# A change to a kernel

A Trainium2 kernel in Tile. Each change is traced through the code before it is run; then its result is given, and at the end why.

## The inputs

From the reference program:

~~~python
D_MODEL = 1024
BATCH = 1
SEQ = 1024
DEPTH = 2
CHUNK = 64
SB_HEADS = 8
SB_HEAD_DIM = D_MODEL // 16
SB_WIDTH = SB_HEADS * SB_HEAD_DIM
SB_BLOCK = 128
HG_HEAD_DIM = D_MODEL // 8
HG_HEADS = 4
HG_WIDTH = HG_HEADS * HG_HEAD_DIM
HG_CHUNK = CHUNK // 4
MIX_WIDTH = SB_WIDTH + HG_WIDTH
IN_WIDTH = 3 * SB_WIDTH + 4 * HG_WIDTH
SPLIT_POINTS = (SB_WIDTH, 2 * SB_WIDTH, 3 * SB_WIDTH,
                3 * SB_WIDTH + HG_WIDTH, 3 * SB_WIDTH + 2 * HG_WIDTH,
                3 * SB_WIDTH + 3 * HG_WIDTH)
CONV_WIDTH = 31
D_FF = 4 * D_MODEL
N_AB = (DEPTH + 1) // 2
N_CONV = DEPTH // 2
RMS_EPS = 1e-6
LN_EPS = 1e-5
kernel_name = "hybrid_stickbreak_hgrn2_conformer_trunk"
_first_inputs = setup_inputs
_narrow_inputs = setup_inputs
~~~

The reference program's inputs, by name, type and shape:

~~~text
x: float32 [1, 1024, 1024]
norm_mix_g: float32 [2, 1024]
norm_ffn_g: float32 [2, 1024]
w_in_ab: float32 [1, 1024, 3584]
w_out_ab: float32 [1, 1024, 1024]
hg_lb_logits: float32 [3, 512]
hg_norm_g: float32 [1, 4, 128]
conv_w_glu: float32 [1, 1024, 2048]
conv_b_glu: float32 [1, 2048]
conv_w_dw: float32 [1, 31, 1024]
conv_b_dw: float32 [1, 1024]
conv_ln_g: float32 [1, 1024]
conv_ln_b: float32 [1, 1024]
conv_w_pw: float32 [1, 1024, 1024]
conv_b_pw: float32 [1, 1024]
w_ff1: float32 [2, 1024, 4096]
w_ff2: float32 [2, 4096, 1024]
final_norm_g: float32 [1024]
~~~

## The kernel

This version passes the check below.

~~~python
from contextlib import ExitStack
import concourse.bass as bass
import concourse.tile as tile
from concourse import mybir
from concourse.masks import make_identity
from concourse._compat import with_exitstack
F32 = mybir.dt.float32
F32R = mybir.dt.float32r
BF16 = mybir.dt.bfloat16
AF = mybir.ActivationFunctionType
ALU = mybir.AluOpType
PSUM = bass.MemoryType.PSUM
P = 128
D = 1024
T = 1024
H = 512
KT = D // P
FT = 32
NTAP = 31
HALO = NTAP - 1
STOP = False
PANELS = (
    "v0a qk0a v0b qk0b qk1a qk1b f0a q0a i0a f0b q0b i0b g0a g0b "
    "qk2a qk2b v1a v1b qk3a qk3b f1a f1b q1a q1b i1a i1b g1a g1b "
    "qk4a qk4b v2a v2b qk5a qk5b f2a f2b q2a q2b i2a i2b g2a g2b "
    "qk6a qk6b v3a v3b qk7a qk7b f3a f3b q3a q3b i3a i3b g3a g3b")
A_SPANS = [(4, 5.5, 8), (8, 9.5, 13), (17.5, 19, 22), (22, 23.5, 27), (31.5, 33, 36), (36, 37.5, 41), (46, 47, 51), (51, 53, 53)]
G_SPANS = [(9, 14), (12, 18), (25, 30), (28, 33), (39, 44), (42, 47), (53, 58)]
G31_SPAN = (0, 1)
GF = 8
PRIO = 400
V_MIX, V_FFN, V_LB, V_HGN = 0, 16, 32, 44
V_BGLU, V_DW, V_BDW, V_LNG, V_LNB, V_BPW, V_FIN = 48, 64, 312, 320, 328, 336, 344
NV = 352
@with_exitstack
def kernel_body(
    ctx: ExitStack,
    tc: tile.TileContext,
    xT: bass.AP,
    vecs: bass.AP,
    w_in: bass.AP,
    w_out: bass.AP,
    w_glu: bass.AP,
    w_pw: bass.AP,
    w_ff1: bass.AP,
    w_ff2: bass.AP,
    out: bass.AP,
):
    nc = tc.nc
    PE, ACT, DVE, POOL = nc.tensor, nc.scalar, nc.vector, nc.gpsimd
    const = ctx.enter_context(tc.tile_pool(name="const", bufs=1))
    wp = ctx.enter_context(tc.tile_pool(name="wp", bufs=3))
    up = ctx.enter_context(tc.tile_pool(name="up", bufs=16))
    hx = ctx.enter_context(tc.tile_pool(name="hx", bufs=2 * KT))
    tp = ctx.enter_context(tc.tile_pool(name="tp", bufs=2))
    pm = ctx.enter_context(tc.tile_pool(name="pm", bufs=2, space=PSUM))
    vec = const.tile([P, NV], F32, name="vec")
    nc.scalar.dma_start(vec, vecs)
    ident = const.tile([P, P], F32, name="ident")
    make_identity(nc, ident)
    ones = const.tile([P, P], F32, name="ones")
    DVE.memset(ones, 1.0)
    nhalf = const.tile([P, 4], F32, name="nhalf")
    POOL.memset(nhalf, -0.5)
    o_dram = [tc.dram_tile([P, T], F32, name=f"o_dram{i}") for i in range(KT)]
    def panel(src, n):
        raw = wp.tile([P, KT * P], F32, tag="wraw", name="wraw", bufs=2)
        nc.sync.dma_start(raw[:, :n], src)
        hl = wp.tile([P, 2, KT * P], F32R, tag="whl", name="whl")
        with tc.high_priority(offset=PRIO):
            ACT.activation(hl[:, 0, :n], raw[:, :n], AF.Copy)
            DVE.tensor_tensor(hl[:, 1, :n], raw[:, :n], hl[:, 0, :n].bitcast(F32), ALU.subtract)
        return hl
    def gemm(ps, hl, mov, koff=0, start=True, stop=True):
        n = len(mov)
        for k in range(n):
            c = slice((k + koff) * P, (k + koff + 1) * P)
            hi, lo = mov[k]
            PE.matmul(ps, hl[:, 0, c], hi, start=start and k == 0, stop=False)
            PE.matmul(ps, hl[:, 0, c], lo, start=False, stop=False)
            PE.matmul(ps, hl[:, 1, c], hi, start=False, stop=stop and k == n - 1)
    def stats(pool, tag, src, count, eps, dst):
        ps = pool.tile([P, H], F32, tag=tag, name="st")
        for c in range(4):
            PE.matmul(ps[:, 2 * c:2 * c + 2], src[:, c * P:(c + 1) * P], ones[:, 0:2],
                      start=True, stop=True, skip_group_check=True)
        m = tp.tile([P, 4], F32, tag="st_m", name="st_m")
        DVE.tensor_scalar(m, ps[:, 0:8:2], 1.0 / count, eps, ALU.mult, ALU.add)
        r = tp.tile([P, 4], F32, tag="st_r", name="st_r")
        POOL.tensor_tensor(r, m, nhalf, ALU.pow)
        t = tp.tile([P, 4], F32, tag="st_t", name="st_t")
        DVE.tensor_tensor(t, r, r, ALU.mult)
        DVE.tensor_tensor(t, t, m, ALU.mult)
        DVE.tensor_scalar(t, t, -0.5, 1.5, ALU.mult, ALU.add)
        DVE.tensor_tensor(r, r, t, ALU.mult)
        pb = pool.tile([P, H], F32, tag=tag, name="stb")
        for c in range(4):
            dg = tp.tile([P, P], F32, tag="st_dg", name="st_dg")
            DVE.tensor_scalar(dg, ident, r[:, c:c + 1], None, ALU.mult)
            PE.matmul(pb[:, c * P:(c + 1) * P], ones, dg, start=True, stop=True, skip_group_check=True)
        ACT.activation(dst, pb, AF.Copy)
    def colsum_sq(src, each=None):
        acc = tp.tile([P, H], F32, tag="acc", name="acc", bufs=1)
        for k in range(KT):
            x = src(k)
            if each is not None:
                each(k, x)
            if k == 0:
                ACT.activation(acc, x, AF.Square)
            else:
                sq = tp.tile([P, H], F32, tag="sq", name="sq")
                ACT.activation(sq, x, AF.Square)
                DVE.tensor_tensor(acc, acc, sq, ALU.add)
        return acc
    def split(t, x):
        ACT.activation(t[:, 0], x, AF.Copy)
        DVE.tensor_tensor(t[:, 1], x, t[:, 0].bitcast(F32), ALU.subtract)
    def utile(name):
        return up.tile([P, 2, H], F32R, tag="u", name=name)
    def parts(ts):
        return [(t[:, 0], t[:, 1]) for t in ts]
    def htile(name):
        return hx.tile([P, H], F32, tag="hx", name=name)
    def scaled(src, gcol, r):
        us = []
        for k in range(KT):
            t = tp.tile([P, H], F32, tag="sq", name="un")
            DVE.scalar_tensor_tensor(t, src(k), vec[:, gcol + k:gcol + k + 1], r, ALU.mult, ALU.mult)
            us.append(utile("u"))
            split(us[k], t)
        return parts(us)
    s1 = ctx.enter_context(ExitStack())
    wk = s1.enter_context(tc.tile_pool(name="wk", bufs=1))
    pz = s1.enter_context(tc.tile_pool(name="pz", bufs=2, space=PSUM))
    xs = [[htile("xk") for _ in range(KT)] for _ in range(2)]
    for hf in range(2):
        for k in range(KT):
            nc.sync.dma_start(xs[hf][k], xT[:, k, hf * H:(hf + 1) * H])
    us = []
    for k in range(KT):
        us.append(utile("u"))
        g = vec[:, V_MIX + k:V_MIX + k + 1]
        with tc.high_priority(offset=PRIO):
            ACT.activation(us[k][:, 0], xs[0][k], AF.Copy, scale=g)
            DVE.scalar_tensor_tensor(us[k][:, 1], xs[0][k], g, us[k][:, 0].bitcast(F32), ALU.mult, ALU.subtract)
    u0 = [parts(us), None]
    rm0 = wk.tile([P, H], F32, name="rm0")
    stats(pz, "tr", colsum_sq(lambda k: xs[0][k]), D, 1e-6, rm0)
    rm1 = wk.tile([P, H], F32, tag="ot", name="rm1", bufs=2)
    stats(pz, "tr", colsum_sq(lambda k: xs[1][k]), D, 1e-6, rm1)
    u0[1] = scaled(lambda k: xs[1][k], V_MIX, rm1)
    lg = vec[:, V_LB:V_LB + 12].rearrange("p (r h) -> p r h", r=3)
    lb = const.tile([P, 4], F32, name="lb")
    lbc = const.tile([P, 4], F32, name="lbc")
    mx = wk.tile([P, 4], F32, name="lbmx")
    ex = wk.tile([P, 3, 4], F32, name="lbex")
    DVE.tensor_tensor(mx, lg[:, 0], lg[:, 1], ALU.max)
    DVE.tensor_tensor(mx, mx, lg[:, 2], ALU.max)
    for r in range(3):
        DVE.tensor_tensor(ex[:, r], lg[:, r], mx, ALU.subtract)
    ACT.activation(ex, ex, AF.Exp)
    DVE.tensor_tensor(mx, ex[:, 0], ex[:, 1], ALU.add)
    DVE.tensor_tensor(mx, mx, ex[:, 2], ALU.add)
    DVE.reciprocal(mx, mx)
    DVE.tensor_tensor(lb, ex[:, 0], mx, ALU.mult)
    DVE.tensor_scalar(lbc, lb, -1.0, 1.0, ALU.mult, ALU.add)
    identb = wk.tile([P, P], BF16, name="identb")
    DVE.tensor_copy(identb, ident)
    negm = wk.tile([P, P], BF16, name="negm")
    POOL.memset(negm, 0.0)
    POOL.affine_select(negm, negm, pattern=[[-1, P]], compare_op=ALU.is_gt, fill=-1e30,
                       base=0, channel_multiplier=1)
    cmask = wk.tile([P, P], F32, name="cmask")
    POOL.memset(cmask, 1.0)
    POOL.affine_select(cmask, cmask, pattern=[[1, P]], compare_op=ALU.is_ge, fill=0.0,
                       base=0, channel_multiplier=-1)
    cm = cmask.rearrange("p (b s) -> p b s", s=32)
    POOL.affine_select(cm, cm, pattern=[[-32, 4], [0, 32]], compare_op=ALU.is_ge,
                       fill=0.0, base=0, channel_multiplier=1)
    N_QK, N_V, N_F, N_Q, N_I, N_G = 0, 8, 12, 16, 20, 24
    wl = {}
    def w_panel(n):
        if n not in wl:
            wl[n] = panel(w_in[n], D)
        return wl[n]
    def proj(n, hf, turn=False):
        ps = pm.tile([P, H], F32, tag="mm", name="mm")
        gemm(ps, w_panel(n), u0[hf])
        if hf and not turn:
            return ps
        raw = wk.tile([P, H], F32, tag="raw", name="raw", bufs=2)
        with tc.high_priority(offset=PRIO):
            if hf:
                ACT.activation(raw, ps, AF.Copy)
            else:
                DVE.tensor_tensor(raw, ps, rm0, ALU.mult)
            if turn:
                for c in range(4):
                    PE.transpose(ps[:, c * P:(c + 1) * P], raw[:, c * P:(c + 1) * P], ident)
                return ps.rearrange("p (c f) -> p c f", c=4)
        return raw
    kl = wk.tile([P, T], F32R, name="kl")
    qs, kd, vn, vh = {}, {}, {}, {}
    def v_proj(pr, hf):
        if hf == 0:
            vn[pr] = wk.tile([P, KT, P], F32, tag="vn", name="vn")
        pt = proj(N_V + pr, hf, turn=True)
        with tc.high_priority(offset=PRIO):
            ACT.activation(vn[pr][:, 4 * hf:4 * hf + 4], pt, AF.Copy)
    def qk_proj(hd, hf):
        if hf == 0:
            kd[hd] = wk.tile([P, T], F32R, tag="kd", name="kd", bufs=2)
        qs[hd, hf] = wk.tile([P, H], F32R, tag="qs", name="qs", bufs=3)
        a, b = (slice(0, 64), slice(64, 128)) if hd % 2 == 0 else (slice(64, 128), slice(0, 64))
        tk = slice(hf * H, (hf + 1) * H)
        ps = proj(N_QK + hd, hf)
        with tc.high_priority(offset=PRIO):
            ACT.activation(kd[hd][b, tk], ps[b], AF.Copy)
            ACT.activation(qs[hd, hf][a], ps[a], AF.Copy)
            DVE.tensor_tensor(kl[a, tk], ps[b], kd[hd][b, tk].bitcast(F32), ALU.subtract)
            DVE.tensor_tensor(qs[hd, hf][b], ps[a], qs[hd, hf][a].bitcast(F32), ALU.subtract)
        nc.gpsimd.dma_start(kd[hd][a, tk], kd[hd][b, tk])
    def v_split(hd, hf):
        h = hd % 2
        t = wk.tile([P, 4, P], F32R, tag=f"vh{hf}", name="vh", bufs=2 - hf)
        hi, lo = t[:, :, 64 * h:64 * h + 64], t[:, :, 64 - 64 * h:128 - 64 * h]
        src = vn[hd // 2][:, 4 * hf:4 * hf + 4, 64 * h:64 * h + 64]
        ACT.activation(hi, src, AF.Copy)
        DVE.tensor_tensor(lo, src, hi.bitcast(F32), ALU.subtract)
        vh[hd, hf] = t
    def attn(hd, hf):
        rows = slice(0, 64) if hd % 2 == 0 else slice(64, 128)
        other = slice(64, 128) if hd % 2 == 0 else slice(0, 64)
        live = {}
        def weights(i):
            nk = (i + 1) * P
            be = wk.tile([P, T], F32, tag="be", name="be", bufs=3)
            ke = wk.tile([P, T], F32, tag="ke", name="ke", bufs=2)
            q = slice((i % 4) * P, (i % 4 + 1) * P)
            for c0 in range(0, nk, H):
                w = min(H, nk - c0)
                z = pz.tile([P, H], F32, tag="z", name="z")
                PE.matmul(z[:, :w], qs[hd, hf][:, q], kd[hd][:, c0:c0 + w], start=True, stop=False)
                if c0 + w == nk:
                    PE.matmul(z[:, w - P:w], identb, negm, start=False, stop=False, skip_group_check=True)
                PE.matmul(z[:, :w], qs[hd, hf][rows, q], kl[rows, c0:c0 + w], start=False, stop=True)
                ACT.activation(ke[:, c0:c0 + w], z[:, :w], AF.Sigmoid, scale=-0.125)
                ACT.activation(be[:, c0:c0 + w], z[:, :w], AF.Sigmoid, scale=0.125)
            kr = ke[:, 0:nk][:, ::-1]
            DVE.tensor_tensor_scan(kr, kr, kr, 1.0, ALU.mult, ALU.min)
            DVE.tensor_tensor(be[:, 0:nk - 1], be[:, 0:nk - 1], ke[:, 1:nk], ALU.mult)
            live[i] = be
        def apply(g, nb, b0):
            qo = g * 256
            i0 = 4 * hf + 2 * g
            pt = pz.tile([P, H], F32, tag="tr", name="wtr")
            pairs = [(0, 0), (0, 1), (1, 0), (1, 1)]
            last = b0 == nb - 2
            if last:
                pairs.remove((1, 0))
            for x, (b, i) in enumerate(pairs):
                PE.transpose(pt[:, x * P:(x + 1) * P],
                             live[i0 + i][:, (b0 + b) * P:(b0 + b + 1) * P], ident)
            n = len(pairs) * P
            wt = wk.tile([P, 2, H], F32R, tag="wt", name="wt", bufs=2)
            ACT.activation(wt[:, 0, :n], pt[:, :n], AF.Copy)
            DVE.tensor_tensor(wt[:, 1, :n], pt[:, :n], wt[:, 0, :n].bitcast(F32), ALU.subtract)
            def mul(b, part, start, stop):
                o = P if last and b == 1 else 0
                PE.matmul(live["av"][:, qo + o:qo + 256], vh[hd, (b0 + b) // 4][:, (b0 + b) % 4, :],
                          wt[:, part, b * 256:b * 256 + 256 - o],
                          start=start, stop=stop, skip_group_check=not (start or stop))
            mul(0, 0, last, False)
            mul(1, 0, False, False)
            mul(1, 1, False, False)
            mul(0, 1, False, b0 == 0)
        def begin():
            if hf == 0:
                v_split(hd, 0)
                v_split(hd, 1)
            live["av"] = pz.tile([P, H], F32, tag="av", name="av")
        def end():
            ot = wk.tile([P, H], F32, tag="ot", name="ot", bufs=2)
            ACT.activation(ot[rows], live["av"][other], AF.Copy)
            DVE.tensor_tensor(ot[rows], live["av"][rows], ot[rows], ALU.add)
            nc.scalar.dma_start(o_dram[hd // 2][rows, hf * H:(hf + 1) * H], ot[rows])
        steps = [begin]
        for g in range(2):
            i0 = 4 * hf + 2 * g
            steps += [lambda i=i0: weights(i), lambda i=i0 + 1: weights(i)]
            steps += [lambda g=g, nb=i0 + 2, b0=b0: apply(g, nb, b0) for b0 in range(i0, -1, -2)]
        return steps + [end]
    two = lambda t: t.rearrange("p (b two) -> p b two", two=2)
    bc = lambda t, n, s: t.unsqueeze(2).broadcast_to([P, n, s])
    hin, carry = {}, {}
    def hg_proj(hd, what, hf):
        n = {"f": N_F, "q": N_Q, "i": N_I, "g": N_G}[what] + hd
        src = proj(n, hf, turn=what == "i")
        t = htile("h" + what)
        with tc.high_priority(offset=PRIO):
            if what == "f":
                ACT.activation(t, src, AF.Sigmoid)
                DVE.tensor_scalar(t, t, lbc[:, hd:hd + 1], lb[:, hd:hd + 1], ALU.mult, ALU.add)
            elif what == "q":
                ACT.activation(t, src, AF.Copy)
            elif what == "i":
                t = t.rearrange("p (c v) -> p c v", c=4)
                ACT.activation(t, src, AF.Copy)
            elif what == "g":
                ACT.activation(t, src, AF.Sigmoid)
                DVE.tensor_tensor(t, t, src, ALU.mult)
        hin[hd, what, hf] = t
    def hg(hd, hf, dst):
        L = {}
        def gates():
            ff, qd = hin[hd, "f", hf], hin[hd, "q", hf]
            pp = htile("hp")
            b16 = lambda t: t.rearrange("p (b s) -> p b s", s=16)
            POOL.memset(pp, 0.0)
            DVE.tensor_copy(b16(pp)[:, :, 0], b16(ff)[:, :, 0])
            DVE.memset(b16(ff)[:, :, 0], 0.0)
            DVE.tensor_tensor_scan(pp, ff, pp, 1.0, ALU.mult, ALU.add)
            tot = wk.tile([P, 32], F32, tag="tot", name="tot")
            DVE.tensor_copy(tot, b16(pp)[:, :, 15])
            DVE.tensor_tensor(qd, qd, pp, ALU.mult)
            DVE.tensor_copy(b16(ff)[:, :, 0], b16(pp)[:, :, 0])
            DVE.tensor_scalar(ff, ff, -1.0, 1.0, ALU.mult, ALU.add)
            DVE.reciprocal(pp, pp)
            L["rtot"] = wk.tile([P, 16], F32, tag="rtot", name="rtot")
            DVE.tensor_copy(L["rtot"], b16(pp)[:, 0::2, 15])
            DVE.tensor_tensor(ff, ff, pp, ALU.mult)
            L["tots"] = [tot]
            for lv in range(3):
                n = 16 >> lv
                x = wk.tile([P, n], F32, tag=f"tot{n}", name="tots")
                DVE.tensor_tensor(x, two(L["tots"][-1])[:, :, 0], two(L["tots"][-1])[:, :, 1], ALU.mult)
                L["tots"].append(x)
        def scores():
            ff, qd = hin[hd, "f", hf], hin[hd, "q", hf]
            z = pz.tile([P, 4, P], F32, tag="z", name="zs")
            for c in range(4):
                cc = slice(c * P, (c + 1) * P)
                PE.matmul(z[:, c], ff[:, cc], qd[:, cc], start=True, stop=True, skip_group_check=True)
            return z
        def level0():
            ff, qd, tot = hin[hd, "f", hf], hin[hd, "q", hf], L["tots"][0]
            b32 = lambda t: t.rearrange("p (b two s) -> p b two s", two=2, s=16)
            DVE.tensor_tensor(b32(qd)[:, :, 0], b32(qd)[:, :, 0], bc(L["rtot"], 16, 16), ALU.mult)
            DVE.tensor_tensor(b32(ff)[:, :, 0], b32(ff)[:, :, 0], bc(two(tot)[:, :, 0], 16, 16), ALU.mult)
            L["sT"] = tp.tile([P, H], F32, tag="acc", name="sT", bufs=1).rearrange("p (c q) -> p c q", c=4)
            z = scores()
            DVE.tensor_tensor(L["sT"], z, cmask.unsqueeze(1).broadcast_to([P, 4, P]), ALU.mult)
            w32 = lambda t: t.rearrange("p (b s) -> p b s", s=32)
            DVE.tensor_tensor(w32(qd), w32(qd), bc(two(tot)[:, :, 0], 16, 32), ALU.mult)
            DVE.tensor_tensor(w32(ff), w32(ff), bc(two(tot)[:, :, 1], 16, 32), ALU.mult)
        def level(lv):
            ff, qd, sT = hin[hd, "f", hf], hin[hd, "q", hf], L["sT"]
            s = 16 << lv
            z = scores()
            for b in range(0, P, 2 * s):
                ACT.activation(sT[b:b + s, :, b + s:b + 2 * s], z[b:b + s, :, b + s:b + 2 * s], AF.Copy)
            nb = H // (2 * s)
            qv = qd.rearrange("p (b two s) -> p b two s", two=2, s=s)
            kv = ff.rearrange("p (b two s) -> p b two s", two=2, s=s)
            tv = two(L["tots"][lv])
            DVE.tensor_tensor(qv[:, :, 1], qv[:, :, 1], bc(tv[:, :, 0], nb, s), ALU.mult)
            DVE.tensor_tensor(kv[:, :, 0], kv[:, :, 0], bc(tv[:, :, 1], nb, s), ALU.mult)
        def state():
            ff, iv = hin[hd, "f", hf], hin[hd, "i", hf]
            pt = pz.tile([P, 4, P], F32, tag="tr", name="ktr")
            for c in range(4):
                PE.transpose(pt[:, c], ff[:, c * P:(c + 1) * P], ident)
            kn = wk.tile([P, H], F32, tag="kn", name="kn").rearrange("p (c d) -> p c d", c=4)
            ACT.activation(kn, pt, AF.Copy)
            n = 4 if hf == 0 else 3
            kv = pz.tile([P, 4, P], F32, tag="tr", name="kv")
            for c in range(n):
                PE.matmul(kv[:, c], kn[:, c], iv[:, c], start=True, stop=True, skip_group_check=True)
            before = [carry.get(hd)]
            st = tp.tile([P, H], F32, tag="sq", name="state").rearrange("p (c v) -> p c v", c=4)
            for c in range(n):
                if c == 3:
                    carry[hd] = new = wk.tile([P, P], F32, tag="carry", name="carry")
                else:
                    new = st[:, c]
                if before[-1] is None:
                    DVE.tensor_copy(new, kv[:, c])
                else:
                    DVE.scalar_tensor_tensor(new, before[-1], L["tots"][3][:, c:c + 1], kv[:, c],
                                             ALU.mult, ALU.add)
                before.append(new)
            L["before"] = before
        def output():
            qd, iv, before = hin[hd, "q", hf], hin[hd, "i", hf], L["before"]
            av = pz.tile([P, 4, P], F32, tag="av", name="ho")
            for c in range(4):
                PE.matmul(av[:, c], iv[:, c], L["sT"][:, c], start=True, stop=before[c] is None)
                if before[c] is not None:
                    PE.matmul(av[:, c], before[c], qd[:, c * P:(c + 1) * P], start=False, stop=True)
            L["av"] = av.rearrange("p c q -> p (c q)")
            sq = tp.tile([P, H], F32, tag="sq", name="hsq")
            ACT.activation(sq, L["av"], AF.Square)
            L["rh"] = wk.tile([P, H], F32, tag="ot", name="hrh", bufs=2)
            stats(pz, "tr", sq, P, 1e-6, L["rh"])
        def finish():
            rh = L["rh"]
            DVE.scalar_tensor_tensor(rh, L["av"], vec[:, V_HGN + hd:V_HGN + hd + 1], rh, ALU.mult, ALU.mult)
            DVE.tensor_tensor(rh, rh, hin[hd, "g", hf], ALU.mult)
            dst(rh)
        return [gates, level0, lambda: level(1), lambda: level(2), state, output, finish]
    def spread(*spans):
        todo = [(a + (b - a) * (i + 0.5) / len(x), j, i) for j, (x, a, b) in enumerate(spans)
                for i in range(len(x))]
        for _, j, i in sorted(todo):
            spans[j][0][i]()
    ht = [[None] * KT, [None] * KT]
    def hs(hf):
        return lambda k: ht[hf][k]
    def o_out(k, hf):
        def put(t):
            nc.scalar.dma_start(o_dram[k][:, hf * H:(hf + 1) * H], t)
        return put
    def load_o(hf, ks):
        us = {}
        for k in ks:
            raw = wp.tile([P, KT * P], F32, tag="wraw", name="oraw", bufs=2)
            nc.scalar.dma_start(raw[:, :H], o_dram[k][:, hf * H:(hf + 1) * H])
            us[k] = utile("ou")
            split(us[k], raw[:, :H])
        return us
    def project(w, u, hf, bias=None):
        for n in range(KT):
            hl = panel(w[n], D)
            ps = pm.tile([P, H], F32, tag="mm", name="mm")
            gemm(ps, hl, u)
            d = hs(hf)(n)
            with tc.high_priority(offset=PRIO):
                if bias is None:
                    DVE.tensor_tensor(d, d, ps, ALU.add)
                else:
                    DVE.scalar_tensor_tensor(d, ps, vec[:, bias + n:bias + n + 1], d, ALU.add, ALU.add)
    def load_x(hf):
        for n in range(KT):
            ht[hf][n] = htile("ht")
            nc.scalar.dma_start(ht[hf][n], xT[:, n, hf * H:(hf + 1) * H])
    panels = []
    for name in PANELS.split():
        f, n, hf = name[:-2], int(name[-2]), "ab".index(name[-1])
        if f == "v":
            panels.append(lambda n=n, hf=hf: v_proj(n, hf))
        elif f == "qk":
            panels.append(lambda n=n, hf=hf: qk_proj(n, hf))
        else:
            panels.append(lambda f=f, n=n, hf=hf: hg_proj(n, f, hf))
    spans = [(panels, 0, len(panels))]
    for hd, (a, b, c) in enumerate(A_SPANS):
        spans += [(attn(hd, 0), a, b)] + ([(attn(hd, 1), b, c)] if hd < 7 else [])
    for n, (a, b) in enumerate(G_SPANS):
        spans.append((hg(n // 2, n % 2, o_out(4 + n // 2, n % 2)), a, b))
    spread(*spans)
    ou = []
    for hf in range(2):
        us = load_o(hf, (4, 5, 6, 0, 1, 2))
        if hf:
            us[7] = utile("ou")
            spread((attn(7, 1), 0, 1), (hg(3, 1, lambda x: split(us[7], x)), *G31_SPAN))
        load_x(hf)
        us.update(load_o(hf, (3,) if hf else (7, 3)))
        ou.append(parts([us[k] for k in range(KT)]))
        if hf == 0:
            project(w_out, ou[0], 0)
    s1.close()
    tq = ctx.enter_context(tc.tile_pool(name="tq", bufs=2))
    hid_p = ctx.enter_context(tc.tile_pool(name="hid", bufs=9))
    cv = ctx.enter_context(tc.tile_pool(name="cv", bufs=1))
    pm2 = ctx.enter_context(tc.tile_pool(name="pm2", bufs=1, space=PSUM))
    def mm():
        return pm2.tile([P, H], F32, tag="mm2", name="mm2", bufs=4)
    def rt():
        return tq.tile([P, H], F32, tag="rbc", name="rbc", bufs=2)
    def norm(hf, gcol):
        r = rt()
        stats(pm2, "st", colsum_sq(hs(hf)), D, 1e-6, r)
        return scaled(hs(hf), gcol, r)
    def mlp_norm(layer, hf):
        return norm(hf, V_FFN + 8 * layer)
    def mlp(layer, hf, u):
        for f0 in range(0, FT, GF):
            hid = []
            for f in range(f0, f0 + GF):
                hl = panel(w_ff1[layer, f], D)
                ps = mm()
                gemm(ps, hl, u)
                with tc.high_priority(offset=PRIO):
                    t = tq.tile([P, H], F32, tag="relu", name="relu")
                    ACT.activation(t, ps, AF.Relu)
                    hh = hid_p.tile([P, 2, H], F32R, tag="hid", name="hid")
                    ACT.activation(hh[:, 0], t, AF.Square)
                    s = tq.tile([P, H], F32, tag="sqr", name="sqr")
                    ACT.activation(s, t, AF.Square)
                    DVE.tensor_tensor(hh[:, 1], s, hh[:, 0].bitcast(F32), ALU.subtract)
                hid.append(hh)
                yield
            for n in range(KT):
                hl = panel(w_ff2[layer, n, :, f0 * P:(f0 + GF) * P], GF * P)
                ps = mm()
                gemm(ps, hl, parts(hid))
                d = hs(hf)(n)
                with tc.high_priority(offset=PRIO):
                    DVE.tensor_tensor(d, d, ps, ALU.add)
                yield
    halo = cv.tile([P, KT, HALO], F32, name="halo")
    def glu(hf, u, c):
        hl = panel(w_glu[KT + c], D)
        pg = pm.tile([P, H], F32, tag="mm", name="pg")
        gemm(pg, hl, u)
        hl = panel(w_glu[c], D)
        pa = pm.tile([P, H], F32, tag="mm", name="pa")
        gemm(pa, hl, u)
        a = cv.tile([P, HALO + H], F32, tag="ay", name="a", bufs=9)
        tg = tq.tile([P, H], F32, tag="tg", name="tg", bufs=1)
        with tc.high_priority(offset=PRIO):
            ACT.activation(tg, pg, AF.Sigmoid, bias=vec[:, V_BGLU + KT + c:V_BGLU + KT + c + 1])
            DVE.scalar_tensor_tensor(a[:, HALO:], pa, vec[:, V_BGLU + c:V_BGLU + c + 1], tg, ALU.add, ALU.mult)
            if hf == 0:
                POOL.memset(a[:, :HALO], 0.0)
                POOL.tensor_copy(halo[:, c], a[:, H:H + HALO])
            else:
                POOL.tensor_copy(a[:, :HALO], halo[:, c])
        return a
    def conv(a, c):
        y = cv.tile([P, HALO + H], F32, tag="ay", name="y", bufs=9)
        y = y[:, :H]
        w = lambda j: vec[:, V_DW + c * NTAP + j:V_DW + c * NTAP + j + 1]
        DVE.tensor_scalar(y, a[:, 0:H], w(0), vec[:, V_BDW + c:V_BDW + c + 1], ALU.mult, ALU.add)
        for j in range(1, NTAP):
            DVE.scalar_tensor_tensor(y, a[:, j:j + H], w(j), y, ALU.mult, ALU.add)
        return y
    def ln_silu(ys):
        acc = tp.tile([P, H], F32, tag="acc", name="lacc", bufs=1)
        DVE.tensor_tensor(acc, ys[0], ys[1], ALU.add)
        for c in range(2, KT):
            DVE.tensor_tensor(acc, acc, ys[c], ALU.add)
        ps = pm2.tile([P, H], F32, tag="st", name="mean")
        PE.matmul(ps, ones, acc, start=True, stop=True)
        mu = tp.tile([P, H], F32, tag="sq", name="mu")
        ACT.activation(mu, ps, AF.Copy, scale=1.0 / D)
        for c in range(KT):
            DVE.tensor_tensor(ys[c], ys[c], mu, ALU.subtract)
        r = rt()
        stats(pm2, "st", colsum_sq(lambda c: ys[c]), D, 1e-5, r)
        res = []
        for c in range(KT):
            DVE.tensor_tensor(ys[c], ys[c], r, ALU.mult)
            DVE.tensor_scalar(ys[c], ys[c], vec[:, V_LNG + c:V_LNG + c + 1],
                              vec[:, V_LNB + c:V_LNB + c + 1], ALU.mult, ALU.add)
            sg = tp.tile([P, H], F32, tag="sq", name="sg")
            ACT.activation(sg, ys[c], AF.Sigmoid)
            DVE.tensor_tensor(sg, ys[c], sg, ALU.mult)
            res.append(utile("cu"))
            split(res[c], sg)
        return parts(res)
    def pw(cu, hf):
        project(w_pw, cu, hf, V_BPW)
    def final(hf):
        r = rt()
        src = hs(hf)
        stats(pm2, "st", colsum_sq(src), D, 1e-6, r)
        for k in range(KT):
            o = tq.tile([P, H], F32, tag="sqr", name="fo")
            DVE.scalar_tensor_tensor(o, src(k), vec[:, V_FIN + k:V_FIN + k + 1], r, ALU.mult, ALU.mult)
            nc.scalar.dma_start(out[:, k, hf * H:(hf + 1) * H], o)
    def steps(gen, n=None):
        for _ in range(n if n is not None else 1000):
            if next(gen, gen) is gen:
                break
    def glu_conv(hf, u, gen, skip):
        ys = []
        for c in range(KT):
            a = glu(hf, u, c)
            ys.append(conv(a, c))
            if c >= skip:
                steps(gen, 4)
        steps(gen, 4 * skip)
        return ys
    ua = mlp_norm(0, 0)
    project(w_out, ou[1], 1)
    if STOP:
        return
    m = mlp(0, 0, ua)
    steps(m, 16)
    ub = mlp_norm(0, 1)
    steps(m)
    ug = norm(0, V_MIX + 8)
    m = mlp(0, 1, ub)
    steps(m, 8)
    ys = glu_conv(0, ug, m, 0)
    cu = ln_silu(ys)
    steps(m)
    ug = norm(1, V_MIX + 8)
    pw(cu, 0)
    ua = mlp_norm(1, 0)
    m = mlp(1, 0, ua)
    ys = glu_conv(1, ug, m, 3)
    cu = ln_silu(ys)
    steps(m, 24)
    pw(cu, 1)
    ub = mlp_norm(1, 1)
    steps(m)
    final(0)
    m = mlp(1, 1, ub)
    steps(m)
    final(1)
def _panels(w):
    import numpy as np
    k, n = w.shape
    return np.ascontiguousarray(w.reshape(k // P, P, n // P, P).transpose(2, 1, 0, 3).reshape(n // P, P, k))
def _cols(v):
    import numpy as np
    return np.ascontiguousarray(v.reshape(-1, P).T)
def layout(inputs):
    import numpy as np
    a = {k: np.asarray(v) for k, v in inputs.items()}
    cols = []
    for hd in range(8):
        qk = [np.arange(64) + 64 * hd, np.arange(64) + 512 + 64 * hd]
        cols += qk if hd % 2 == 0 else qk[::-1]
    cols = np.concatenate(cols + [np.arange(512) + c for c in (1024, 2048, 1536, 2560, 3072)])
    dw = a["conv_w_dw"][0].T.reshape(KT, P, NTAP).transpose(1, 0, 2).reshape(P, KT * NTAP)
    vecs = np.concatenate([
        _cols(a["norm_mix_g"]), _cols(a["norm_ffn_g"]), _cols(a["hg_lb_logits"]), _cols(a["hg_norm_g"]),
        _cols(a["conv_b_glu"]), dw, _cols(a["conv_b_dw"]), _cols(a["conv_ln_g"]), _cols(a["conv_ln_b"]),
        _cols(a["conv_b_pw"]), _cols(a["final_norm_g"])], axis=1)
    return {
        "xT": np.ascontiguousarray(a["x"][0].T.reshape(KT, P, T).transpose(1, 0, 2)),
        "vecs": np.ascontiguousarray(vecs),
        "w_in": _panels(a["w_in_ab"][0][:, cols]),
        "w_out": _panels(a["w_out_ab"][0]),
        "w_glu": _panels(a["conv_w_glu"][0]),
        "w_pw": _panels(a["conv_w_pw"][0]),
        "w_ff1": np.stack([_panels(w) for w in a["w_ff1"]]),
        "w_ff2": np.stack([_panels(w) for w in a["w_ff2"]]),
    }
def kernel(**inputs):
    import numpy as np
    import concourse.bacc as _bacc
    import concourse.tile as _tile
    from concourse import mybir as _mybir
    from concourse.bass_utils import run_bass_kernel_spmd as _run
    nc = _bacc.Bacc("TRN2", target_bir_lowering=False, num_devices=1)
    arrays = layout(inputs)
    args = [nc.dram_tensor(k, v.shape, _mybir.dt.from_np(v.dtype), kind="ExternalInput").ap()
            for k, v in arrays.items()]
    args.append(nc.dram_tensor("outT", (P, KT, T), F32, kind="ExternalOutput").ap())
    with _tile.TileContext(nc) as tc:
        kernel_body(tc, *args)
    r = _run(nc, [arrays], core_ids=[0])
    got = r.results[0]["outT"]
    return np.ascontiguousarray(got.transpose(2, 1, 0).reshape(1, T, D))
~~~

## The check

Each version is built for the chip and then run in the instruction-level simulator with its race detector on. The run must end, and the outputs must be finite and agree with the reference within bounds. A version can fail by a data race, a semaphore race, a deadlock, NaN or inf, wrong values, a read of memory that it has not written, or a refusal by the build. The simulator fills memory that was never written with NaN and refuses most reads of bytes that still belong to an earlier tile. Tile gives a tile its slot at its first write; tiles of one tag take their slots in the order in which the code first writes them, while other ready work may be reordered; a deadlock over slots is found when the kernel is built.

## Change 1, to the kernel above

~~~diff
--- before.py
+++ after.py
@@ -19,14 +19,14 @@
 NTAP = 31
 HALO = NTAP - 1
 STOP = False
-PANELS = (
+TOKENS = (
     "v0a qk0a v0b qk0b qk1a qk1b f0a q0a i0a f0b q0b i0b g0a g0b "
     "qk2a qk2b v1a v1b qk3a qk3b f1a f1b q1a q1b i1a i1b g1a g1b "
     "qk4a qk4b v2a v2b qk5a qk5b f2a f2b q2a q2b i2a i2b g2a g2b "
-    "qk6a qk6b v3a v3b qk7a qk7b f3a f3b q3a q3b i3a i3b g3a g3b")
-A_SPANS = [(4, 5.5, 8), (8, 9.5, 13), (17.5, 19, 22), (22, 23.5, 27), (31.5, 33, 36), (36, 37.5, 41), (46, 47, 51), (51, 53, 53)]
-G_SPANS = [(9, 14), (12, 18), (25, 30), (28, 33), (39, 44), (42, 47), (53, 58)]
-G31_SPAN = (0, 1)
+    "qk6a v3a qk7a f3a q3a i3a g3a qk6b v3b qk7b L "
+    "f3b q3b i3b g3b o0 o1 o2 o3 o4 o5 o6 o7 N " + 16 * "m " )
+A_SPANS = [(4, 5.5, 5.5, 8), (8, 9.5, 9.5, 13), (17.5, 19, 19, 22), (22, 23.5, 23.5, 27), (31.5, 33, 33, 36), (36, 37.5, 37.5, 41), (44, 46, 51, 64), (46, 50, 64, 78)]
+G_SPANS = [(9, 14), (12, 18), (25, 30), (28, 33), (39, 44), (42, 47), (48, 53), (58, 74)]
 GF = 8
 PRIO = 400
 V_MIX, V_FFN, V_LB, V_HGN = 0, 16, 32, 44
@@ -144,7 +144,7 @@
             ACT.activation(us[k][:, 0], xs[0][k], AF.Copy, scale=g)
             DVE.scalar_tensor_tensor(us[k][:, 1], xs[0][k], g, us[k][:, 0].bitcast(F32), ALU.mult, ALU.subtract)
     u0 = [parts(us), None]
-    rm0 = wk.tile([P, H], F32, name="rm0")
+    rm0 = wk.tile([P, H], F32, tag="rm0", name="rm0")
     stats(pz, "tr", colsum_sq(lambda k: xs[0][k]), D, 1e-6, rm0)
     rm1 = wk.tile([P, H], F32, tag="ot", name="rm1", bufs=2)
     stats(pz, "tr", colsum_sq(lambda k: xs[1][k]), D, 1e-6, rm1)
@@ -178,11 +178,16 @@
     POOL.affine_select(cm, cm, pattern=[[-32, 4], [0, 32]], compare_op=ALU.is_ge,
                        fill=0.0, base=0, channel_multiplier=1)
     N_QK, N_V, N_F, N_Q, N_I, N_G = 0, 8, 12, 16, 20, 24
-    wl = {}
+    wl = []
     def w_panel(n):
-        if n not in wl:
-            wl[n] = panel(w_in[n], D)
-        return wl[n]
+        for m, hl in wl:
+            if m == n:
+                return hl
+        hl = panel(w_in[n], D)
+        wl.append((n, hl))
+        if len(wl) > 2:
+            wl.pop(0)
+        return hl
     def proj(n, hf, turn=False):
         ps = pm.tile([P, H], F32, tag="mm", name="mm")
         gemm(ps, w_panel(n), u0[hf])
@@ -275,9 +280,7 @@
             mul(1, 1, False, False)
             mul(0, 1, False, b0 == 0)
         def begin():
-            if hf == 0:
-                v_split(hd, 0)
-                v_split(hd, 1)
+            v_split(hd, hf)
             live["av"] = pz.tile([P, H], F32, tag="av", name="av")
         def end():
             ot = wk.tile([P, H], F32, tag="ot", name="ot", bufs=2)
@@ -428,8 +431,8 @@
             us[k] = utile("ou")
             split(us[k], raw[:, :H])
         return us
-    def project(w, u, hf, bias=None):
-        for n in range(KT):
+    def project(w, u, hf, bias=None, ns=range(KT)):
+        for n in ns:
             hl = panel(w[n], D)
             ps = pm.tile([P, H], F32, tag="mm", name="mm")
             gemm(ps, hl, u)
@@ -443,45 +446,21 @@
         for n in range(KT):
             ht[hf][n] = htile("ht")
             nc.scalar.dma_start(ht[hf][n], xT[:, n, hf * H:(hf + 1) * H])
-    panels = []
-    for name in PANELS.split():
-        f, n, hf = name[:-2], int(name[-2]), "ab".index(name[-1])
-        if f == "v":
-            panels.append(lambda n=n, hf=hf: v_proj(n, hf))
-        elif f == "qk":
-            panels.append(lambda n=n, hf=hf: qk_proj(n, hf))
+    late = []
+    def mm():
+        return late[3].tile([P, H], F32, tag="mm2", name="mm2", bufs=4) if late else \
+            pm.tile([P, H], F32, tag="mm", name="mm")
+    def norm(hf, gcol):
+        acc = colsum_sq(hs(hf))
+        if late:
+            r = rt()
+            stats(late[3], "st", acc, D, 1e-6, r)
         else:
-            panels.append(lambda f=f, n=n, hf=hf: hg_proj(n, f, hf))
-    spans = [(panels, 0, len(panels))]
-    for hd, (a, b, c) in enumerate(A_SPANS):
-        spans += [(attn(hd, 0), a, b)] + ([(attn(hd, 1), b, c)] if hd < 7 else [])
-    for n, (a, b) in enumerate(G_SPANS):
-        spans.append((hg(n // 2, n % 2, o_out(4 + n // 2, n % 2)), a, b))
-    spread(*spans)
-    ou = []
-    for hf in range(2):
-        us = load_o(hf, (4, 5, 6, 0, 1, 2))
-        if hf:
-            us[7] = utile("ou")
-            spread((attn(7, 1), 0, 1), (hg(3, 1, lambda x: split(us[7], x)), *G31_SPAN))
-        load_x(hf)
-        us.update(load_o(hf, (3,) if hf else (7, 3)))
-        ou.append(parts([us[k] for k in range(KT)]))
-        if hf == 0:
-            project(w_out, ou[0], 0)
-    s1.close()
-    tq = ctx.enter_context(tc.tile_pool(name="tq", bufs=2))
-    hid_p = ctx.enter_context(tc.tile_pool(name="hid", bufs=9))
-    cv = ctx.enter_context(tc.tile_pool(name="cv", bufs=1))
-    pm2 = ctx.enter_context(tc.tile_pool(name="pm2", bufs=1, space=PSUM))
-    def mm():
-        return pm2.tile([P, H], F32, tag="mm2", name="mm2", bufs=4)
+            r = wk.tile([P, H], F32, tag="rm0", name="rbc0")
+            stats(pz, "tr", acc, D, 1e-6, r)
+        return scaled(hs(hf), gcol, r)
     def rt():
-        return tq.tile([P, H], F32, tag="rbc", name="rbc", bufs=2)
-    def norm(hf, gcol):
-        r = rt()
-        stats(pm2, "st", colsum_sq(hs(hf)), D, 1e-6, r)
-        return scaled(hs(hf), gcol, r)
+        return late[0].tile([P, H], F32, tag="rbc", name="rbc", bufs=2)
     def mlp_norm(layer, hf):
         return norm(hf, V_FFN + 8 * layer)
     def mlp(layer, hf, u):
@@ -492,11 +471,16 @@
                 ps = mm()
                 gemm(ps, hl, u)
                 with tc.high_priority(offset=PRIO):
-                    t = tq.tile([P, H], F32, tag="relu", name="relu")
+                    if late:
+                        t = late[0].tile([P, H], F32, tag="relu", name="relu")
+                        hh = late[1].tile([P, 2, H], F32R, tag="hid", name="hid")
+                        s = late[0].tile([P, H], F32, tag="sqr", name="sqr")
+                    else:
+                        t = wk.tile([P, H], F32, tag="raw", name="relu", bufs=2)
+                        hh = utile("hid")
+                        s = wk.tile([P, H], F32, tag="raw", name="sqr", bufs=2)
                     ACT.activation(t, ps, AF.Relu)
-                    hh = hid_p.tile([P, 2, H], F32R, tag="hid", name="hid")
                     ACT.activation(hh[:, 0], t, AF.Square)
-                    s = tq.tile([P, H], F32, tag="sqr", name="sqr")
                     ACT.activation(s, t, AF.Square)
                     DVE.tensor_tensor(hh[:, 1], s, hh[:, 0].bitcast(F32), ALU.subtract)
                 hid.append(hh)
@@ -509,6 +493,43 @@
                 with tc.high_priority(offset=PRIO):
                     DVE.tensor_tensor(d, d, ps, ALU.add)
                 yield
+    ou = {}
+    ms = []
+    def load_ou(hf):
+        ou[hf] = load_o(hf, (4, 5, 6, 0, 1, 2, 7, 3))
+        ou[hf] = parts([ou[hf][k] for k in range(KT)])
+    def first_norm():
+        ms.append(mlp(0, 0, mlp_norm(0, 0)))
+    gemms = []
+    for name in TOKENS.split():
+        if name == "L":
+            gemms.append(lambda: (load_x(0), load_ou(0)))
+        elif name == "N":
+            gemms.append(first_norm)
+        elif name == "m":
+            gemms.append(lambda: next(ms[0]))
+        elif name[0] == "o":
+            gemms.append(lambda n=int(name[1]): project(w_out, ou[0], 0, ns=[n]))
+        else:
+            f, n, hf = name[:-2], int(name[-2]), "ab".index(name[-1])
+            if f == "v":
+                gemms.append(lambda n=n, hf=hf: v_proj(n, hf))
+            elif f == "qk":
+                gemms.append(lambda n=n, hf=hf: qk_proj(n, hf))
+            else:
+                gemms.append(lambda f=f, n=n, hf=hf: hg_proj(n, f, hf))
+    spans = [(gemms, 0, len(gemms))]
+    for hd, (a, b, c, d) in enumerate(A_SPANS):
+        spans += [(attn(hd, 0), a, b), (attn(hd, 1), c, d)]
+    for n, (a, b) in enumerate(G_SPANS):
+        spans.append((hg(n // 2, n % 2, o_out(4 + n // 2, n % 2)), a, b))
+    spread(*spans)
+    s1.close()
+    tq = ctx.enter_context(tc.tile_pool(name="tq", bufs=2))
+    hid_p = ctx.enter_context(tc.tile_pool(name="hid", bufs=9))
+    cv = ctx.enter_context(tc.tile_pool(name="cv", bufs=1))
+    pm2 = ctx.enter_context(tc.tile_pool(name="pm2", bufs=1, space=PSUM))
+    late += [tq, hid_p, cv, pm2]
     halo = cv.tile([P, KT, HALO], F32, name="halo")
     def glu(hf, u, c):
         hl = panel(w_glu[KT + c], D)
@@ -583,11 +604,13 @@
                 steps(gen, 4)
         steps(gen, 4 * skip)
         return ys
-    ua = mlp_norm(0, 0)
+    m = ms[0]
+    load_x(1)
+    load_ou(1)
+    steps(m, 16)
     project(w_out, ou[1], 1)
     if STOP:
         return
-    m = mlp(0, 0, ua)
     steps(m, 16)
     ub = mlp_norm(0, 1)
     steps(m)
~~~

### Trace

1. The diff in order:
   - `PANELS` becomes `TOKENS`, with an `L` token, `o0`..`o7`, `N` and 16 `m`.
   - `A_SPANS` gets four numbers a row, `G_SPANS` gets eight rows, and `G31_SPAN` goes.
   - `rm0` gets the tag "rm0" (pool `wk`, one slot).
   - `w_panel` keeps two entries (tag "whl").
   - `begin` splits only its own half (tags vh0, vh1).
   - `project` takes `ns`.
   - `mm`, `norm` and `mlp` get an early form before `late` is filled (tags "mm", "raw", "u", "tr", "rm0").
   - `load_ou`, `first_norm` and the token loop are new.
   - The tail takes `m = ms[0]`, then loads half 1 and projects it.

2. Token positions. The first three lines have 14 names each, so indices 0-41. Then qk6a 42, v3a 43, qk7a 44, f3a 45, q3a 46, i3a 47, g3a 48, qk6b 49, v3b 50, qk7b 51, L 52, f3b 53, q3b 54, i3b 55, g3b 56, o0..o7 57-64, N 65, m 66-81. That is 82 tokens over a span of 82, so `spread` puts token i at i + 0.5.

3. `w_panel`: do the two entries ever hand out a stale panel? For v0a qk0a v0b qk0b the list is {v0, qk0} and both second halves hit. At f0b the list holds q0 and i0, so f0 is loaded again. A popped entry is only a Python reference, and its tile is released after its own readers. It closes.

4. `v_split` by half: `apply` reads `vh[hd, (b0 + b) // 4]`. Half 0 has b at most 3, so key 0. Half 1 reads keys 0 and 1, written at its own `begin` and the earlier one. For heads 6 and 7, vh0 holds two live tiles in two slots. vh1 holds head 6's, whose readers end by 64, before head 7's `begin` past 64. vn[3] is written at 43.5 and 50.5. `attn(6,0)` begins past 44 and `attn(6,1)` past 51. It closes.

5. `qs` has three slots, in the order (6,0), (7,0), (6,1), (7,1). The fourth needs (6,0), whose readers end by 46; it is written at 51.5. `kd` holds heads 6 and 7 in two slots. `kl` rows differ by parity. No conflict.

6. Tag "u", 16 slots: u0[0] and u0[1] fill them. `load_ou(0)` at 52.5 needs eight, and the last half-0 projection is g3a at 48.5. The norm at 65.5 takes the slots of u0[1], last read by g3b at 56.5. The eight hid tiles take the slots of ou[0] after o7. ou[1] follows the hid tiles. This sequence closes.

7. Does `L` read only what has been written? `load_o(0, ...)` includes k=7, so it reads `o_dram[7][:, 0:512]`. Its writer is `put` in `finish` of `hg(3, 0)`, span (48, 53), seven steps: the last is at 48 + 5*6.5/7 = 52.64. `L` is at 52.5. The read is therefore issued before the only write of that range, and Tile would order the write after the read. At run time that DMA would bring never-written DRAM into `ou`. This is a fault of the run, whatever its timing.

8. The "hx" slots: at 52.5, eight `ht` tiles join the four of head 3 half 0, then four of half 1: 16. The half-0 tiles free at `finish`, and hp of half 1 comes at 59.14. `load_x(1)` comes after all `hg` steps. No cycle here.

9. Tag "acc" in pool `tp`, `bufs=1`. It is used by `colsum_sq` and by `L["sT"] = tp.tile([P, H], F32, tag="acc", name="sT", bufs=1)`. `hg(3, 1)` has span (58, 74) and its steps fall at 59.14 gates, 61.43 level0, 63.71 level 1, 66.00 level 2, 68.29 state, 70.57 output, 72.86 finish. `N` runs `first_norm` at 65.5. So sT is first written at 61.43, and `acc` of the norm comes next in the tag at 65.5, while sT is still to be read by `PE.matmul(av[:, c], iv[:, c], L["sT"][:, c], ...)` at 70.57.

10. Can the scheduler escape by running the later `hg` steps first? Those steps must then need nothing of the norm. `state` takes `st = tp.tile([P, H], F32, tag="sq", name="state")`. Tag "sq" has two slots, and its tiles are first written in code order. Ahead of it at 65.5 stand seven `sq` tiles of `colsum_sq` and eight `un` tiles of `scaled`.
   - The first two `sq` tiles can be written, but each is released only after `DVE.tensor_tensor(acc, acc, sq, ALU.add)`, which needs `acc`. The third then has no slot.
   - The `un` tiles also need r, which needs `stats` of `acc`.
   - `st` therefore cannot be written until `acc` is.
   - In half 1, `before[0]` is the carry, and `new = st[:, c]` for c = 0, 1, 2, so the output matmuls for c = 1..3 read `before[c]` out of st. The last reads of sT wait for st.

   The circle is: acc waits for the release of sT, sT for the output matmuls, those for st, and st for the "sq" tiles that wait for acc. Reordering other ready work does not open it.

11. Did the earlier kernel have this overlap? There the `hg` steps ran inside `spread` with no norm between, and `norm` came after `s1.close()`. `hg(3, 0)` of the new version has sT from 49.07 to 51.93, with no `colsum_sq` inside. Only the pair `hg(3, 1)` and `N` collides.

12. The remaining early forms: "raw" gives `relu` and `sqr` one slot each of two, released within the step. "rm0" is free after g3a. PSUM tags in `s1` are unchanged, and `late` is filled after `s1.close()`. Nothing further in "raw" and "rm0".

13. Weighing: step 10 is a slot cycle on every schedule, and it is found when the kernel is built. The unwritten read of step 7 would show only in a run, so it is met second. The forecast is a deadlock over the single "acc" slot together with the ordered "sq" slots.

Verdict before the run: it deadlocks (chance of passing: 2 in 100).

### Result

The version deadlocked.

~~~text
DeadlockException: Deadlock detected!
Tile ht_5924 (needed by I-5925, InstDMACopy from kernel.py::448) is waiting for a slot of tag 'hx' of pool 'hx' (bufs=16); all of that tag's slots are held by hf_4524, hg_4665, hi_4621, hq_4572, ht_4420, ht_4422, ht_4424, ht_4426, ht_4428, ht_4430, ht_4432, ht_4434, ht_5916, ht_5918, ht_5920, ht_5922.
Tile sq_5061 (needed by I-5062, InstActivation from kernel.py::112) is waiting for a slot of tag 'sq' (without tag= or offset=, a tile's tag is its name) of pool 'tp' (bufs=2); all of that tag's slots are held by sq_5055, sq_5058.
Tile acc_5053 (needed by I-5054, InstActivation from kernel.py::109) is waiting for a slot of tag 'acc' (without tag= or offset=, a tile's tag is its name) of pool 'tp' (bufs=1); all of that tag's slots are held by sT_4879.
Tile whl_5334 (needed by I-5335, InstActivation from kernel.py::71) is waiting for a slot of tag 'whl' (without tag= or offset=, a tile's tag is its name) of pool 'wp' (bufs=3); all of that tag's slots are held by whl_5170, whl_5222, whl_5285.
Tile wraw_5473 (needed by I-5474, InstDMACopy from kernel.py::68) is waiting for a slot of tag 'wraw' (without tag= or offset=, a tile's tag is its name) of pool 'wp' (bufs=2); all of that tag's slots are held by wraw_5332, wraw_5381.
Tile be_5510 (needed by I-5516, InstActivation from kernel.py::253) is waiting for a slot of tag 'be' (without tag= or offset=, a tile's tag is its name) of pool 'wk' (bufs=3); all of that tag's slots are held by be_5145, be_5205, be_5458.
If the tiles on a line above must be live at the same time, raise bufs= for their tag or give some of them another tag.
  line 678, in kernel: with _tile.TileContext(nc) as tc:
~~~

## Trying a fix

Steps 9 and 10 found it: acc_5053 waits for sT_4879, sq_5061 for sq_5055 and sq_5058. Ending `hg(3, 1)` before `N` at 65.5 adds no SBUF. Step 7's premature read at `L` is mended too: `hg(3, 0)` must finish before 52.5.

~~~diff
--- before.py
+++ after.py
@@ -27,5 +27,5 @@
     "f3b q3b i3b g3b o0 o1 o2 o3 o4 o5 o6 o7 N " + 16 * "m " )
 A_SPANS = [(4, 5.5, 5.5, 8), (8, 9.5, 9.5, 13), (17.5, 19, 19, 22), (22, 23.5, 23.5, 27), (31.5, 33, 33, 36), (36, 37.5, 37.5, 41), (44, 46, 51, 64), (46, 50, 64, 78)]
-G_SPANS = [(9, 14), (12, 18), (25, 30), (28, 33), (39, 44), (42, 47), (48, 53), (58, 74)]
+G_SPANS = [(9, 14), (12, 18), (25, 30), (28, 33), (39, 44), (42, 47), (48, 52), (58, 65)]
 GF = 8
 PRIO = 400
~~~

The last steps now fall at 51.71 and 64.5, before `L` at 52.5 and `N` at 65.5. `sT` of half 1 lives from 59.5 to 63.5, clear of the norm. Code order then needs at most 16 "u" and 16 "hx" tiles, and two "av" tiles around 63.5, so it is itself a valid slot schedule. No tile is added. The risk left is a runtime fault in the early MLP path that the deadlock hid. Chance of passing: 88 in 100.

The patched version passed the check.

The run confirms that both spans together build and give correct values; the patched version was not run on a chip. The patch cures the slot cycle, and it gives up the overlap of the last steps of `hg(3, 1)` with `N` and the first `m` tokens. `sT` and the norm still share the single "acc" slot, so an end of that span late enough to put `state` behind `N` again would bring the cycle back. The (48, 52) hunk was not tested alone.

## Why change 1 failed

The rule is the check's: tiles of one tag are first written in the order in which the code writes them, so a tile that holds the only slot of a tag must not need, for its last read, a tile that stands, in another tag, behind tiles that leave it no slot until the newcomer is written. In the first kernel every call of `norm` came after both calls of `spread` and after `s1.close()`, and every `load_o` came after the first call, `spread(*spans)`.

On a chip. The build stops while the instructions are being ordered, so no program exists and nothing reaches a chip.

The trace in hindsight. Steps 9 and 10 decided it.

Step 10's "The last reads of sT wait for st" holds through the order of the matmuls on `av`: the matmul that reads `sT` is not the one that reads `before[c]`, but for c = 2 and 3 it comes behind one that reads `st`.

Step 8's "The half-0 tiles free at `finish`" and "No cycle here" hold, although the message lists `ht_5924` as waiting on a full "hx", held by head 3 half 1's four and twelve `ht`. That wait is fed by the cycle.

Step 7's early read, 52.5 against 52.64, was never met in a run, since the build stopped first; the patched version ends that span at 52, which puts the write at 51.71.

To carry over. When a change moves work between the steps of another routine, list the tags both use, and for each tag whose slots can all be held, above all one with a single slot, check whether the earlier tile's last reader needs a tile that is queued, in code order, behind tiles of a second tag that leave it no slot until the newcomer is written.
